# A change to a kernel

A Trainium2 kernel in Tile. Each change is traced through the code before it is run; then its result is given, and at the end why.

## The inputs

From the reference program:

~~~python
D_MODEL = 1024
BATCH = 1
SEQ = 256
DEPTH = 1
MEM_LEN = 256
HEAD_DIM = 128
ATTN_HEADS = 6
ATTN_KV_HEADS = 2
ATTN_GROUP = ATTN_HEADS // ATTN_KV_HEADS
WINDOW = 128
BLOCK = 128
ROPE_DIM = HEAD_DIM // 4
ROPE_THETA = 500000.0
LRU_WIDTH = 768
LRU_BLOCKS = 6
LRU_BLOCK_W = LRU_WIDTH // LRU_BLOCKS
CONV_WIDTH = 4
CONV_LEFT = CONV_WIDTH // 2
LRU_C = 8.0
MEM_HEADS = 4
N_BRANCH = 3
PEER_HEADS = 8
PEER_KEYS = 128
PEER_EXPERTS = PEER_KEYS * PEER_KEYS
PEER_QDIM = 256
PEER_HALF = PEER_QDIM // 2
PEER_TOPK = 16
PEER_CHUNK = 128
EPS = 1e-6
NEG_INF = -1e30
ATTN_Q_W = ATTN_HEADS * HEAD_DIM
ATTN_KV_W = ATTN_KV_HEADS * HEAD_DIM
MEM_Q_W = MEM_HEADS * HEAD_DIM
GATE_W = N_BRANCH * D_MODEL
IN_W = ATTN_Q_W + 2 * ATTN_KV_W + 2 * LRU_WIDTH + MEM_Q_W + GATE_W
DEPTH_2 = 2
N_MIXERS = 2
D_FF = 4 * D_MODEL
RMS_EPS = 1e-6
NEG_INF_2 = -1e30
GDN_HEADS = D_MODEL // 128
GDN_DK = 128
GDN_DV = 128
GDN_CONV = 5
GDN_CHUNK = 64
GDN_QKV = GDN_HEADS * (2 * GDN_DK + GDN_DV)
def setup_inputs(seed=0):
    out = dict(first_inputs(seed))
    for name, value in second_inputs(seed + 1).items():
        if name != "x":
            out[name + "_2"] = value
    return out
def setup_inputs(seed=0):
    import zlib
    import numpy as np
    out = dict(_drawn_inputs(seed))
    spreads = {}
    factors = {'g_mix': 2.789,
     'g_mem': 7.456,
     'gate_b': 6.191,
     'attn_sink': 64.0,
     'lru_br': 8.0,
     'lru_bi': 6.516,
     'norm_mix_2': 3.122,
     'norm_final_2': 23.495,
     'rel_bias_2': 50.368,
     'gdn_norm_w_2': 16.45,
     'g_ffn': 8.0,
     'norm_mlp_2': 8.0,
     'dswa_w_in_2': 2.858,
     'dswa_w_out_2': 2.842}
    for name, (base, spread) in spreads.items():
        noise = np.random.default_rng([zlib.crc32(name.encode()), seed]).standard_normal(out[name].shape)
        drawn = base * np.exp(spread * noise) if base else spread * noise
        out[name] = __import__('jax').numpy.asarray(drawn.astype(out[name].dtype))
    for name, factor in factors.items():
        out[name] = (out[name] * factor).astype(out[name].dtype)
    return out
~~~

## The kernel

This version passes the check below. Parts that the changes do not touch are left out, as marked.

~~~python
import math
from contextlib import ExitStack
import numpy as np
import concourse.bass as bass
import concourse.tile as tile
from concourse import mybir
from concourse.masks import make_identity
F32 = mybir.dt.float32
F32R = mybir.dt.float32r
I32 = mybir.dt.int32
U32 = mybir.dt.uint32
BF16 = mybir.dt.bfloat16
# ... lines 13 to 15 left out
PSUM = bass.MemoryType.PSUM
DRAM = bass.MemoryType.DRAM
T = 256
NEG = -1e30
EPS = 1e-6
# ... lines 21 to 32 left out
_COLS = {}
# ... lines 34 to 44 left out
def _lay(inp):
    f = {k: np.asarray(v) for k, v in inp.items()}
    A = {}
# ... lines 48 to 52 left out
    parts, at = [], 0
# ... lines 54 to 135 left out
    tri = np.stack([j[:, None] <= j[None, :], j[:, None] >= j[None, :]], axis=1)
    A["tri"] = np.ascontiguousarray(tri.astype(np.float32))
    lv = []
# ... lines 139 to 145 left out
class Stream:
    def __init__(self, nc, plan, raw, his, los, read, cut, pool):
        self.nc, self.plan, self.raw, self.his, self.los, self.pool = nc, plan, raw, his, los, pool
        self.read, self.cut = read, cut
        self.nr = self.ns = self.nu = 0
        self.r, self.s = {}, {}
# ... lines 152 to 177 left out
class Bg:
    def __init__(self, lanes=1):
        self.q = []
        self.c = 0.0
        self.lanes, self.at = lanes, 0
    def add(self, *gens):
        self.q.extend(gens)
    def one(self):
        while self.q:
            self.at = (self.at + 1) % min(self.lanes, len(self.q))
            try:
                next(self.q[self.at])
                return
            except StopIteration:
                self.q.pop(self.at)
    def step(self, n=1):
        self.c += n
        while self.c >= 1:
            self.c -= 1
            self.one()
# ... lines 198 to 210 stand in the diff
    ctx = ExitStack()
    with ctx:
        const = ctx.enter_context(tc.tile_pool(name="const", bufs=1))
        wraw = ctx.enter_context(tc.tile_pool(name="wraw", bufs=4))
        whi = ctx.enter_context(tc.tile_pool(name="whi", bufs=3))
        wlo = ctx.enter_context(tc.tile_pool(name="wlo", bufs=3))
        res = ctx.enter_context(tc.tile_pool(name="res", bufs=1))
        opr = ctx.enter_context(tc.tile_pool(name="opr", bufs=1))
        sml = ctx.enter_context(tc.tile_pool(name="sml", bufs=2))
        acc_p = ctx.enter_context(tc.tile_pool(name="acc", bufs=4, space=PSUM))
        dram = ctx.enter_context(tc.tile_pool(name="dram", bufs=1, space=DRAM))
        mm_p = ctx.enter_context(tc.tile_pool(name="mm", bufs=2, space=PSUM))
        aux_p = ctx.enter_context(tc.tile_pool(name="aux", bufs=2, space=PSUM))
        plan = []
        def seq(name, n=None, idx=None):
            for i in (idx if idx is not None else range(n)):
                plan.append(((name, i), a[name][i]))
# ... lines 228 to 266 left out
        bg = Bg()
        def mm(o, l, r, start, stop):
            x = PE.matmul(o, l, r, start=start, stop=stop, skip_group_check=True)
            if dbg is not None:
                dbg.append((st.plan[st.nu - 1][0], x.ins.name))
        def split(hi, lo, src, scale=1.0):
# ... lines 273 to 281 left out
        def aux(nm="aux"):
            return aux_p.tile([128, 512], F32, name=nm, tag="aux")
        def gemm_y(key, X, kts=range(8), ps=None, first=True, last=True):
            hi, lo = st.get(key)
            if ps is None:
                ps = mm_p.tile([128, 512], F32, name="mmps", tag="mm")[:, :T]
            kts = list(kts)
            for j, kt in enumerate(kts):
                w = slice(j * 128, (j + 1) * 128)
                mm3(ps, hi[:, w], lo[:, w], X[0][:, kt, :], X[1][:, kt, :],
                    first and j == 0, last and j == len(kts) - 1)
            return ps
        def acc_new():
            return [acc_p.tile([128, 512], F32, name="acc", tag="acc") for _ in range(4)]
        def gemm_k(key, xh, xl, acc, first, last):
            hi, lo = st.get(key)
            for n in range(8):
                w = slice(n * 128, (n + 1) * 128)
                o = acc[n // 2][:, (n % 2) * T:(n % 2) * T + T]
                mm3(o, hi[:, w], lo[:, w], xh, xl, first and n % 2 == 0, last)
        ident = const.tile([128, 128], F32, name="ident")
        make_identity(nc, ident)
        ones = const.tile([128, 128], F32, name="ones")
# ... lines 305 to 309 left out
        def col(name, j=None):
            at, w = _COLS[name]
# ... lines 312 to 348 left out
        with ExitStack() as pa:
            A1 = pa.enter_context(tc.tile_pool(name="A1", bufs=1))
            lp = pa.enter_context(tc.tile_pool(name="lp", bufs=2))
# ... lines 352 to 390 left out
            kf = lp.tile([32, T], F32, name="kf", tag="lb")
# ... lines 392 to 412 left out
            t1, t2, t3, t4 = (A1.tile([128, 12], F32, name=f"spt{i}") for i in range(4))
            V.tensor_scalar(t4, col("lru_lambda"), -1.0, None, op0=ALU.mult)
            softplus(spp, t4, t1, t2, t3)
            V.tensor_scalar(spn, spp, -8.0, None, op0=ALU.mult)
            V.tensor_scalar(spp, spp, 8.0, None, op0=ALU.mult)
            bo = (A1.tile([128, 16, T], F32R, name="bhi"), A1.tile([128, 16, T], F32R, name="blo"))
            def attn(qT, kT, v, vcol, mask, sink, kt, scale):
                sc = acc_p.tile([128, 512], F32, name="sc", tag="acc")
                for b in range(2):
                    mm(sc[:, b * T:(b + 1) * T], qT[:, b * 128:(b + 1) * 128], kT, True, True)
                yield
                s = lp.tile([128, 2, T], F32, name="s", tag="la")
                nm = lp.tile([128, 2], F32, name="nm", tag="nm")
                sm = lp.tile([128, 2], F32, name="sm", tag="sm")
                sc3 = sc.rearrange("p (b k) -> p b k", b=2)
                if mask is not None:
                    V.scalar_tensor_tensor(s, sc3, scale, mask, op0=ALU.mult, op1=ALU.add)
# ... lines 430 to 456 left out
                po = aux("po")
# ... lines 458 to 463 left out
            for n in range(6):
# ... lines 465 to 467 left out
                for j, d in ((0, -2), (1, -1), (3, 1)):
                    lo_, hi_ = max(0, -d), T - max(0, d)
# ... lines 470 to 554 left out
            bg2 = Bg()
# ... lines 556 to 576 left out
            bg2.drain()
            bg.drain()
# ... lines 579 to 622 left out
        with ExitStack() as pb:
# ... lines 624 to 652 left out
            def topk():
# ... lines 654 to 667 left out
                for t in range(2):
                    for q in range(16):
                        sc = sck[:, t * 16 + q, :]
# ... lines 671 to 765 left out
            bg.drain()
# ... lines 767 to 772 left out
            bg.drain()
            bg.add(scatter(1))
            acc = acc_new()
            cq = (opr.tile([128, 8, T], F32R, name="chi", tag="xhi"), opr.tile([128, 8, T], F32R, name="clo", tag="xlo"))
            for c in range(128):
# ... lines 778 to 782 left out
                if c == 63:
                    bg.drain()
# ... lines 785 to 792 left out
        with ExitStack() as pc:
            C1p = pc.enter_context(tc.tile_pool(name="C1", bufs=1))
            cp = pc.enter_context(tc.tile_pool(name="cp", bufs=2))
            gcs = pc.enter_context(tc.tile_pool(name="gcs", bufs=1))
# ... lines 797 to 804 stand in the diff
            V.memset(hsel, 0.0)
            V.memset(hsel[:, 3:4], 1.0)
# ... lines 807 to 813 stand in the diff
                split(hx[0][:, kt, :], hx[1][:, kt, :], xr[:, kt, :], gfm[:, kt:kt + 1])
                sq = cp.tile([128, 2, T], F32, name="sq2", tag="P")
                S.activation(sq[:, 0, :], xr[:, kt, :], AF.Square)
                S.activation(sq[:, 1, :], xr[:, kt, :], AF.Square, scale=col("g_final", kt))
                V.scalar_tensor_tensor(sq[:, 1, :], sq[:, 0, :], EPS, sq[:, 1, :], op0=ALU.mult, op1=ALU.add)
                mm(ssa[:, :], ones, sq.rearrange("p a t -> p (a t)"), kt == 0, kt == 7)
            rc = sml.tile([128, T], F32, name="rc", tag="rstd", bufs=1)
            S.activation(rc, ssa[:, T:], AF.Sqrt, bias=e2[:, 0:1], scale=1.0 / 1024)
            V.reciprocal(rc, rc)
# ... lines 823 to 841 stand in the diff
                ea = q[:, 4, 0]
                p = aux("abT")
                for t in range(2):
# ... lines 845 to 875 stand in the diff
                    V.tensor_mul(x, ps, rc)
                    S.activation(y, x, AF.Copy, scale=col("gdn_conv", 2 * 24 + base))
                    for j in (0, 1, 3, 4):
                        d = j - 2
# ... lines 880 to 888 stand in the diff
                for t in range(2):
                    w = slice(t * 128, (t + 1) * 128)
                    PE.transpose(p[:, w], kf[:, h, w], ident)
                    mm(p[:, T + t * 128:T + (t + 1) * 128], kf[:, h, w], kf[:, h, w], True, True)
                sq = cp.tile([128, 128], F32, name="ksq", tag="ksq")
                for t in range(2):
                    S.activation(sq, p[:, t * 128:(t + 1) * 128], AF.Square, accum_out=ssk[:, t, h:h + 1])
# ... lines 896 to 935 stand in the diff
                for u, h, t, d in us:
                    V.scalar_tensor_tensor(U[:, u, :], kk[:, h, t, :], rk2b[:, t, d, h:h + 1], D[:, u, :],
# ... lines 938 to 951 stand in the diff
                for b in range(4):
                    w = slice(32 * b, 32 * b + 32)
                    nc.sync.dma_start(out=ud[g, b].rearrange("i d r c -> r (i d) c"), in_=U[w, us, w])
                yield
                if g == 0:
                    Lf, Mf, pr = (kvs[:, i, T:] for i in (4, 5, 6))
                else:
                    Lf, Mf, pr = (kk[:, i].rearrange("p t k -> p (t k)") for i in range(3))
                L, M = (q.rearrange("p (r c) -> p r c", c=16) for q in (Lf, Mf))
                def part(q, d, s_):
                    w = slice(16 * s_, 16 * s_ + 16)
                    return q[:, :, d, w, w].rearrange("b i r c -> (b i) r c")
                for d in range(2):
                    for s_ in range(2):
                        at = 64 * d + 32 * s_
# ... lines 967 to 972 left out
                for i in range(1, 16):
                    q = pr[:, :i * i].rearrange("p (c j) -> p c j", j=i)
                    V.tensor_tensor(q, M[:, 0:i, 0:i].rearrange("p j c -> p c j"),
                                    L[:, i, None, 0:i].to_broadcast([128, i, i]), op=ALU.mult)
                    V.tensor_reduce(M[:, i, 0:i], q, axis=AX.X, op=ALU.add)
# ... lines 978 to 1053 stand in the diff
                    w = slice(t * 128, (t + 1) * 128)
                    mm(p[:, w], kf[:, h, w], qf[:, h, w], True, True)
                for t in range(2):
                    for d in range(2):
                        u = (h * 2 + t) * 2 + d
                        V.scalar_tensor_tensor(D[:, u, :], p[:, t * 128:(t + 1) * 128], rk[:, t, h:h + 1], D[:, u, :],
# ... lines 1060 to 1108 stand in the diff
                    s1 = cp.tile([128, 2, T], F32, name="s1", tag="P")
                    S.activation(s1[:, 0, :], oT[h], AF.Square)
                    S.activation(s1[:, 1, :], qf[:, h, :], AF.Square, scale=128 * math.sqrt(EPS))
                    V.tensor_add(s1[:, 0, :], s1[:, 0, :], s1[:, 1, :])
                    mm(pn[:4, :T], hsel[:, 3 - i:7 - i], s1[:, 0, :], i == 0, i == 3)
                S.activation(onorm, pn[:4, :T], AF.Sqrt, scale=1.0 / 128, bias=e2[:4, 2:3])
                V.reciprocal(onorm, onorm)
                yield
                for q in range(2):
                    ps = aux("of")
                    for j in range(2):
                        i = 2 * q + j
                        h = 4 * g + i
                        mm(ps[:, j * T:(j + 1) * T], ident[:4, i:i + 1].to_broadcast([4, 128]), onorm, True, True)
                        V.tensor_mul(oT[h], oT[h], ps[:, j * T:(j + 1) * T])
# ... lines 1124 to 1158 stand in the diff
                    p = aux("vT")
                    for t in range(2):
                        PE.transpose(p[:, t * 128:(t + 1) * 128], vf[:, t * 128:(t + 1) * 128], ident)
# ... lines 1162 to 1196 stand in the diff
                split(yh[0][:, h, :], yh[1][:, h, :], oT[h])
                gemm_k(("g_out", h), yh[0][:, h, :], yh[1][:, h, :], acc, h == 0, h == 7)
                if h == 0:
                    xr = res.tile([128, 8, T], F32, name="xr", tag="x")
# ... lines 1201 to 1208 left out
        def mlp(i):
# ... lines 1210 to 1212 left out
            r2 = rstd_of(ss[:, :T], 1024)
            V.tensor_mul(r2, r2, r2)
            acc = acc_new()
            with tc.tile_pool(name="mp", bufs=3) as mp:
# ... lines 1217 to 1235 left out
        with ExitStack() as pd:
            D1 = pd.enter_context(tc.tile_pool(name="D1", bufs=1))
            dp = pd.enter_context(tc.tile_pool(name="dp", bufs=2))
# ... lines 1239 to 1254 left out
            b0 = bd[:, :]
# ... lines 1256 to 1272 left out
            kd_ = D1.tile([128, 9, T], F32, name="kd")
# ... lines 1274 to 1279 left out
            for hp in range(3):
                pouts = None
                sP = {}
                for e in range(2):
                    hd = 2 * hp + e
                    s = dp.tile([128, 3, 2, T], F32, name="s", tag="s")
                    mx = dp.tile([128, 3, 2], F32, name="mx", tag="mx")
                    for g in range(3):
                        h = 6 * g + hd
                        bt = dp.tile([128, 2, T], F32, name="bt", tag="bt", bufs=3)
                        nc.gpsimd.dma_start(out=bt, in_=bass.AP(tensor=b0.tensor, offset=b0.offset + h * 512,
                                                               ap=[[1, 128], [128, 2], [1, 256]]))
                        n, o = h // 2, 64 * (h % 2)
                        sc = acc_p.tile([128, 512], F32, name="dsc", tag="acc")
                        for b in range(2):
                            mm(sc[:, b * T:(b + 1) * T], qd[o:o + 64, n, b * 128:(b + 1) * 128], kd_[o:o + 64, n, :], True, True)
                        V.scalar_tensor_tensor(s[:, g], sc.rearrange("p (b k) -> p b k", b=2), 0.125, bt,
                                               op0=ALU.mult, op1=ALU.add)
                    V.tensor_reduce(mx, s, axis=AX.X, op=ALU.max, negate=False)
                    nm = dp.tile([128, 3, 2], F32, name="nm", tag="nm")
                    V.tensor_scalar(nm, mx, -1.0, None, op0=ALU.mult)
# ... lines 1301 to 1304 left out
                    M = dp.tile([128, 2], F32, name="M", tag="M")
# ... lines 1306 to 1316 left out
                for g in range(3):
                    po = mm_p.tile([128, 512], F32, name="dpo", tag="mm")
# ... lines 1319 to 1330 left out
            acc = acc_new()
# ... lines 1332 to 1364 left out
~~~

## The check

Each version is built for the chip and then run in the instruction-level simulator with its race detector on. The run must end, and the outputs must be finite and agree with the reference within bounds. A version can fail by a data race, a semaphore race, a deadlock, NaN or inf, wrong values, a read of memory that it has not written, or a refusal by the build. The simulator fills memory that was never written with NaN and refuses most reads of bytes that still belong to an earlier tile. Tile gives a tile its slot at its first write; tiles of one tag take their slots in the order in which the code first writes them, while other ready work may be reordered; a deadlock over slots is found when the kernel is built.

## Change 1, to the kernel above

~~~diff
--- before.py
+++ after.py
@@ -198,13 +198,49 @@
     def drain(self):
         while self.q:
             self.one()
-DPOOL = True
+class Tasks:
+    def __init__(self, done, lanes=1):
+        self.ps = None
+        self.q, self.live, self.done, self.lanes, self.at, self.c = [], [], done, lanes, 0, 0.0
+    def add(self, name, after, gen):
+        self.q.append((name, after, gen))
+    def one(self):
+        while len(self.live) < self.lanes:
+            r = next((t for t in self.q if self.done.issuperset(t[1])), None)
+            if r is None:
+                break
+            self.q.remove(r)
+            if self.ps is not None:
+                p = self.ps.pop(0)
+                r = (r[0], p, r[2](*p))
+            self.live.append(r)
+        if not self.live:
+            return False
+        self.at = (self.at + 1) % len(self.live)
+        t = self.live[self.at]
+        try:
+            next(t[2])
+        except StopIteration:
+            self.done.add(t[0])
+            if self.ps is not None:
+                self.ps.append(t[1])
+            self.live.remove(t)
+            self.at -= 1
+        return True
+    def step(self, n=1):
+        self.c += n
+        while self.c >= 1:
+            self.c -= 1
+            self.one()
 HP = 100
 READ = 4
 POOLED = lambda name, i: name in ("g_ab", "g_k", "g_q", "g_v", "g_z")
 PC = 1024
-GDN_ORDER = "kkkkkkkkzzzzqqqqvvvvqqqqvvvvzzzz"
-P = dict(k=(1, 1, 0), z=(2, 2, 1), q=(2, 2, 1), v=(2, 2, 2))
+GDN_ORDER = "kkkkkkkkqqqqvvvvqqqqvvvvzzzzzzzz"
+KTANH = True
+P = dict(k=(1.2, 1, 1, 0, 0, 0), q=(1, 1, 2, 1, 2, 0), v=(1, 1, 2, 1, 2, 0), z=(1, 1, 2, 1, 3, 1))
+QE = "V"
+ULG = False
 def build(tc, a, out, stop=None, dbg=None):
     nc = tc.nc
     V, S, PE, G = nc.vector, nc.scalar, nc.tensor, nc.gpsimd
@@ -797,8 +833,13 @@
             hx = (opr.tile([128, 8, T], F32R, name="ghi", tag="xhi"), opr.tile([128, 8, T], F32R, name="glo", tag="xlo"))
             tri = gcs.tile([128, 2, 128], F32, name="tri")
             nc.gpsimd.dma_start(out=tri, in_=a["tri"])
-            dmask = gcs.tile([128, 2, 128], F32, name="dmask")
+            past = gcs.tile([128, 2, 128], F32, name="past")
+            for d in range(2):
+                V.tensor_sub(past[:, d, :], tri[:, 1 - d, :], ident)
+            dmask = gcs.tile([128, 2, 128], BF16, name="dmask")
             V.tensor_scalar(dmask, tri, -1.0, -NEG, op0=ALU.add, op1=ALU.mult)
+            identb = gcs.tile([128, 128], BF16, name="identb")
+            V.tensor_copy(identb, ident)
             lmask = gcs.tile([128, 1, 128], F32, name="lmask")
             nc.gpsimd.dma_start(out=lmask, in_=a["lmask"])
             hsel = gcs.tile([128, 8], F32, name="hsel")
@@ -807,7 +848,7 @@
             gfm = gcs.tile([128, 8], F32, name="gfm")
             V.tensor_mul(gfm, col("g_final"), col("norm_mix0"))
             e2 = gcs.tile([128, 4], F32, name="e2")
-            for j, v in enumerate((EPS * EPS, EPS, 128 * EPS * EPS, 0.0)):
+            for j, v in enumerate((EPS * EPS, 4 * EPS, 128 * EPS * EPS, 0.0)):
                 V.memset(e2[:, j:j + 1], v)
             ssa = aux("ssa")
             for kt in range(8):
@@ -823,19 +864,17 @@
             r1 = rstd_of(ssa[:, :T], 1024, name="rstdm")
             xsp = dram.tile([128, 8, T], F32, name="xsp")
             nc.gpsimd.dma_start(out=xsp, in_=xr)
-            zsp = dram.tile([128, 8, T], F32, name="zsp")
             kf, qf = (C1p.tile([128, 8, T], F32, name=n) for n in ("kf", "qf"))
             kv = C1p.tile([128, 8, 4, 128], F32, name="kv")
-            gbc = C1p.tile([128, 16, T], F32, name="gbc")
+            eg = C1p.tile([128, 8, T], F32, name="eg")
+            zs = C1p.tile([128, 8, T], F32, name="zs")
             U = C1p.tile([128, 32, 128], F32, name="U")
             D = C1p.tile([128, 32, 128], F32, name="D")
             ps = gemm_y(("g_ab", 0), hx)
             kvs = kv.rearrange("p h f c -> p h (f c)")
             ab = kvs[:32, 4, T:]
             V.tensor_mul(ab, ps[:32], rc[:32])
-            gcol = gcs.tile([128, 2, 4, 8], F32, name="gcol")
-            grow = kvs[:8, 6:8, T:]
-            gd = dram.tile([16, T], F32, name="gd")
+            beta, rk2b, brk, neg, kd = (gcs.tile([128, 2, 2, 8], F32, name=f"cw{i}") for i in range(5))
             def decay():
                 q = kvs[:, 5, T:].rearrange("p (i t r) -> p i t r", i=8, t=2)
                 xg, t1, t2, t3 = (q[:, i] for i in range(4))
@@ -845,31 +884,38 @@
                     PE.transpose(p[:, t * 32:(t + 1) * 32], ab[:, t * 128:(t + 1) * 128], ident[:32, :32])
                 pv = p[:, :64].rearrange("p (t r) -> p t r", t=2)
                 V.tensor_tensor(xg, pv[:, :, 0:16], col("gdn_ab")[:, None, 16:32].to_broadcast([128, 2, 16]), op=ALU.add)
-                beta = gcol[:, :, 2:4, :].rearrange("p t b h -> p t (b h)")
-                S.activation(beta, pv[:, :, 16:32], AF.Tanh, scale=0.5)
+                S.activation(beta.rearrange("p t b h -> p t (b h)"), pv[:, :, 16:32], AF.Tanh, scale=0.5)
                 V.tensor_scalar(beta, beta, 0.5, 0.5, op0=ALU.mult, op1=ALU.add)
                 softplus(xg, xg, t1, t2, t3)
                 S.activation(ea, col("gdn_ab")[:, 0:16], AF.Exp)
                 V.scalar_tensor_tensor(xg, xg, -1.0, ea[:, None, :].to_broadcast([128, 2, 16]), op0=ALU.mult, op1=ALU.mult)
-                p = aux("gcum")
-                for d in range(2):
+                yield
+                p = aux("gsum")
+                for i, (m, dst) in enumerate(((tri, neg), (past, kd))):
                     for t in range(2):
-                        mm(p[:8, d * T + t * 128:d * T + (t + 1) * 128], xg[:, t, 8 * d:8 * d + 8], tri[:, d, :], True, True)
-                S.activation(grow, p[:8].rearrange("p (d t) -> p d t", d=2), AF.Copy)
-                nc.gpsimd.dma_start(out=gd.rearrange("(d h) t -> h d t", d=2), in_=grow)
-                p = aux("gcc")
-                for t in range(2):
+                        for d in range(2):
+                            o = (i * 2 + t) * 16 + 8 * d
+                            mm(p[:, o:o + 8], m[:, d, :], xg[:, t, 8 * d:8 * d + 8], True, True)
+                    S.activation(dst, p[:, 32 * i:32 * i + 32].rearrange("p (t d h) -> p t d h", t=2, d=2), AF.Exp)
+                V.tensor_scalar(neg, neg, -1.0, None, op0=ALU.mult)
+                yield
+                for h in range(8):
+                    r = cp.tile([128, 2, 2, 128], F32, name="gr", tag="P")
+                    xh = xg.rearrange("p t (d h) -> p t d h", d=2)[:, :, :, h]
+                    V.tensor_tensor(r, tri[:, None, :, :].to_broadcast([128, 2, 2, 128]),
+                                    xh[:, :, :, None].to_broadcast([128, 2, 2, 128]), op=ALU.mult)
+                    p = aux("gd")
+                    pv = p.rearrange("p (t d i) -> p t d i", t=2, d=2)
                     for d in range(2):
-                        o = t * 16 + 8 * d
-                        mm(p[:, o:o + 8], tri[:, d, :], xg[:, t, 8 * d:8 * d + 8], True, True)
-                V.tensor_copy(gcol[:, :, 0:2, :], p[:, :32].rearrange("p (t b h) -> p t b h", t=2, b=2))
-                g0 = gd[:, :]
-                for d in range(2):
-                    nc.gpsimd.dma_start(out=gbc[:, 8 * d:8 * d + 8, :],
-                                        in_=bass.AP(tensor=g0.tensor, offset=g0.offset + 8 * d * T, ap=[[0, 128], [1, 8 * T]])
-                                        .rearrange("p (h t) -> p h t", h=8))
-                yield
-            def conv(ps, base, dst):
+                        mm(pv[:, :, d, :], past[:, d, :], r[:, :, d, :], d == 0, False)
+                    for d in range(2):
+                        mm(pv[:, :, d, :], identb, dmask[:, d, None, :].to_broadcast([128, 2, 128]), False, d == 1)
+                    S.activation(D[:, 4 * h:4 * h + 4, :], p.rearrange("p (u c) -> p u c", u=4), AF.Exp)
+                    p = aux("ge")
+                    mm(p[:, :T], ones, r.rearrange("p t d i -> p (t d i)")[:, 128:384], True, True)
+                    S.activation(eg[:, h, :], p[:, :T], AF.Exp)
+                    yield
+            def conv(ps, base, dst, tanh=False):
                 x = cp.tile([128, T], F32, name="cx", tag="cx")
                 y = cp.tile([128, T], F32, name="cy", tag="cy")
                 with tc.high_priority(HP):
@@ -880,9 +926,12 @@
                         lo_, hi_ = max(0, -d), T - max(0, d)
                         V.scalar_tensor_tensor(y[:, lo_:hi_], x[:, lo_ + d:hi_ + d], col("gdn_conv", j * 24 + base), y[:, lo_:hi_],
                                                op0=ALU.mult, op1=ALU.add)
-                    S.activation(dst, y, AF.Silu)
+                    if tanh:
+                        S.activation(x, y, AF.Tanh, scale=0.5)
+                        V.scalar_tensor_tensor(dst, x, 1.0, y, op0=ALU.add, op1=ALU.mult)
+                    else:
+                        S.activation(dst, y, AF.Silu)
             ssk = gcs.tile([128, 2, 8], F32, name="ssk")
-            cw = [gcs.tile([128, 2, 2, 8], F32, name=f"cw{i}") for i in range(5)]
             nk, rk = (gcs.tile([128, 2, 8], F32, name=n) for n in ("nk", "rk"))
             def kstage(h):
                 p = aux("kT")
@@ -896,40 +945,14 @@
                 S.activation(kv[:, h, 0:2, :], p[:, :T].rearrange("p (t k) -> p t k", t=2), AF.Copy)
                 S.activation(kk[:, h], p[:, T:].rearrange("p (t k) -> p t k", t=2), AF.Copy)
                 yield
-            rk2b, brk, neg, kd, glc = cw
-            def decays():
-                E = G if DPOOL else V
-                Dv = D.rearrange("p (h t d) c -> p h t d c", t=2, d=2)
-                for g in range(2):
-                    hs = slice(4 * g, 4 * g + 4)
-                    for t in range(2):
-                        for d in range(2):
-                            E.tensor_tensor(Dv[:, hs, t, d], gbc[:, 8 * d + 4 * g:8 * d + 4 * g + 4, t * 128:(t + 1) * 128],
-                                            dmask[:, d, None, :].to_broadcast([128, 4, 128]), op=ALU.add)
-                ngc = gcs.tile([128, 2, 2, 8], F32, name="ngc")
-                V.tensor_scalar(ngc, gcol[:, :, 0:2, :], -1.0, None, op0=ALU.mult)
-                for t in range(2):
-                    V.tensor_copy(glc[:, t, 0, :], gbc[:, 0:8, t * 128 + 127])
-                    V.tensor_copy(glc[:, t, 1, :], gbc[:, 8:16, t * 128])
-                V.tensor_tensor(kd, glc, gcol[:, :, 0:2, :], op=ALU.subtract)
-                x = S.activation(kd, kd, AF.Exp)
-                for src, dst in ((gcol[:, :, 0:2, :], neg), (gbc[:, 0:8, 128:256],) * 2, (gbc[:, 8:16, 0:128],) * 2):
-                    with tc.issue_after(x.ins):
-                        x = S.activation(dst, src, AF.Exp)
-                for h in range(8):
-                    for t in range(2):
-                        for d in range(2):
-                            with tc.issue_after(x.ins):
-                                x = S.activation(Dv[:, h, t, d], Dv[:, h, t, d], AF.Exp, bias=ngc[:, t, d, h:h + 1])
-                V.tensor_scalar(neg, neg, -1.0, None, op0=ALU.mult)
-                yield
-            def columns():
-                S.activation(nk, ssk, AF.Sqrt, bias=e2[:, 1:2])
-                V.reciprocal(rk, nk)
-                rkb = rk[:, :, None, :].to_broadcast([128, 2, 2, 8])
-                V.tensor_tensor(brk, gcol[:, :, 2:4, :], rkb, op=ALU.mult)
-                V.tensor_tensor(rk2b, brk, rkb, op=ALU.mult)
-                V.tensor_tensor(kd, kd, rkb, op=ALU.mult)
+            def columns(g):
+                hs = slice(4 * g, 4 * g + 4)
+                S.activation(nk[:, :, hs], ssk[:, :, hs], AF.Sqrt, bias=e2[:, 1:2])
+                V.reciprocal(rk[:, :, hs], nk[:, :, hs])
+                rkb = rk[:, :, None, hs].to_broadcast([128, 2, 2, 4])
+                V.tensor_tensor(brk[:, :, :, hs], beta[:, :, :, hs], rkb, op=ALU.mult)
+                V.tensor_tensor(rk2b[:, :, :, hs], brk[:, :, :, hs], rkb, op=ALU.mult)
+                V.tensor_tensor(kd[:, :, :, hs], kd[:, :, :, hs], rkb, op=ALU.mult)
                 yield
             def ustage(g):
                 us = [((h * 2 + t) * 2 + d, h, t, d) for h in range(4 * g, 4 * g + 4) for t in range(2) for d in range(2)]
@@ -938,14 +961,14 @@
                                            op0=ALU.mult, op1=ALU.mult)
                     if u % 8 == 7:
                         yield
-            X = C1p.tile([128, 32, 128], F32, name="X")
-            Y = C1p.tile([128, 32, 128], F32, name="Y")
+            XY = C1p.tile([128, 16, 2, 2, 128], F32, name="XY")
             ud = dram.tile([2, 4, 8, 2, 32, 32], F32, name="ud")
-            xyd = dram.tile([2, 2, 4, 8, 2, 32, 32], F32, name="xyd")
+            xyd = dram.tile([2, 4, 8, 2, 2, 32, 32], F32, name="xyd")
             def zeros():
-                G.memset(X, 0.0)
-                nc.sync.dma_start(out=xyd.rearrange("g q b i d r c -> (g q b i) (d r c)"), in_=X[:, 0:16, :])
-                G.memset(Y, 0.0)
+                G.memset(XY[:, 0:8], 0.0)
+                nc.sync.dma_start(out=xyd.rearrange("g b i q e r c -> (g b i q) (e r c)"),
+                                  in_=XY[:, 0:4].rearrange("p s x e c -> p (s x e c)"))
+                G.memset(XY[:, 8:16], 0.0)
                 yield
             def blocks(g):
                 us = slice(16 * g, 16 * g + 16)
@@ -978,76 +1001,68 @@
                     if i % 5 == 0:
                         yield
                 V.tensor_copy(L, M.rearrange("p r c -> p c r"))
+                to = xyd[g].rearrange("b i q e r c -> q b i e r c")
                 for d in range(2):
                     for s_ in range(2):
                         at = 64 * d + 32 * s_
-                        nc.sync.dma_start(out=part(xyd[g, d], d, s_), in_=M[at:at + 32])
-                        nc.sync.dma_start(out=part(xyd[g, 1 - d], d, s_), in_=L[at:at + 32])
-                yield
-                for q, dst in enumerate((X, Y)):
-                    for b in range(4):
-                        w = slice(32 * b, 32 * b + 32)
-                        nc.sync.dma_start(out=dst[w, us, w], in_=xyd[g, q, b].rearrange("i d r c -> r (i d) c"))
-                yield
-            def accps(nm):
-                return acc_p.tile([128, 512], F32, name=nm, tag="acc")
-            zt = [C1p.tile([128, 4, 128], F32, name=f"zt{i}") for i in range(2)]
-            for z in zt:
-                G.memset(z, 0.0)
-            def off(lv, d, lower):
-                b = 32 << (lv - 1)
-                for r in range(0, 128, 2 * b):
-                    lo_, hi_ = slice(r, r + b), slice(r + b, r + 2 * b)
-                    yield (hi_, lo_) if lower else (lo_, hi_)
-            def level(h, lv):
-                u0 = 4 * h
-                Xh, Yh, Uh = (q[:, u0:u0 + 4, :] for q in (X, Y, U))
-                pz = accps("pz")
-                p4 = lambda q: q.rearrange("p (u c) -> p u c", u=4)
-                if lv == 0:
-                    ul = cp.tile([128, 4, 128], F32, name="ul", tag="P")
-                    V.tensor_tensor(ul, Uh, lmask[:, 0:1, :].to_broadcast([128, 4, 128]), op=ALU.mult)
-                else:
-                    ul = Uh
-                for u in range(4):
-                    mm(pz[:, u * 128:(u + 1) * 128], ul[:, u, :], Xh[:, u, :], True, True)
-                yield
-                if lv == 0:
-                    z = cp.tile([128, 4, 128], F32, name="z", tag="Q")
-                    S.activation(z, p4(pz), AF.Copy)
-                else:
-                    z = zt[lv - 1]
-                    for d in range(2):
-                        for r, c in off(lv, d, d == 0):
-                            S.activation(z[r, d::2, c], p4(pz)[r, d::2, c], AF.Copy)
-                if lv < 2:
-                    px = accps("px")
-                    for u in range(4):
-                        mm(px[:, u * 128:(u + 1) * 128], Yh[:, u, :], z[:, u, :], True, True)
-                py = accps("py")
-                for u in range(4):
-                    mm(py[:, u * 128:(u + 1) * 128], z[:, u, :], Yh[:, u, :], True, True)
-                if lv == 0:
-                    V.tensor_sub(Xh, Xh, p4(px))
-                    V.tensor_sub(Yh, Yh, p4(py))
-                else:
-                    for d in range(2):
-                        if lv < 2:
-                            for r, c in off(lv, d, d == 0):
-                                S.activation(Xh[r, d::2, c], p4(px)[r, d::2, c], AF.Copy, scale=-1.0)
-                        for r, c in off(lv, d, d == 1):
-                            S.activation(Yh[r, d::2, c], p4(py)[r, d::2, c], AF.Copy, scale=-1.0)
-                yield
-            def levels(hs):
-                for lv in range(3):
-                    gens = [level(h, lv) for h in hs]
-                    while gens:
-                        for g in list(gens):
-                            try:
-                                next(g)
-                            except StopIteration:
-                                gens.remove(g)
-                        yield
+                        nc.sync.dma_start(out=part(to[d], 0, s_), in_=M[at:at + 32])
+                        nc.sync.dma_start(out=part(to[1 - d], 1, s_), in_=L[at:at + 32])
+                yield
+                for b in range(4):
+                    w = slice(32 * b, 32 * b + 32)
+                    nc.sync.dma_start(out=XY[w, 8 * g:8 * g + 8, :, :, w].rearrange("p s x e c -> p (s x e) c"),
+                                      in_=xyd[g, b].rearrange("i q e r c -> r (i q e) c"))
+                yield
+            z0 = C1p.tile([128, 4, 2, 128], F32, name="z0")
+            G.memset(z0, 0.0)
+            def levels(hp, A, B):
+                xy = XY[:, 4 * hp:4 * hp + 4]
+                Xs = lambda s_, d: xy[:, s_, 0, d, :]
+                Ys = lambda s_, d: xy[:, s_, 1, 1 - d, :]
+                Us = lambda s_, d: U[:, 8 * hp + 2 * s_ + d, :]
+                sd = [(s_, d) for s_ in range(4) for d in range(2)]
+                alt = lambda q, e: q.rearrange("p (n s b) -> p s n b", s=2, b=16)[:, e]
+                alt3 = lambda q, e: q.rearrange("p u (n s b) -> p s u n b", s=2, b=16)[:, e]
+                ul = [cp.tile([128, 4, 128], F32, name="ul", tag="P") for _ in range(2)]
+                for i in range(2):
+                    (G if ULG else V).tensor_tensor(ul[i], U[:, 8 * hp + 4 * i:8 * hp + 4 * i + 4, :],
+                                                    lmask[:, 0:1, :].to_broadcast([128, 4, 128]), op=ALU.mult)
+                pz = A.rearrange("p (d s c) -> p d s c", d=2, s=4)
+                for s_, d in sd:
+                    mm(pz[:, d, s_, :], ul[s_ // 2][:, s_ % 2 * 2 + d, :], alt(Xs(s_, d), d), True, True)
+                yield
+                for d in range(2):
+                    S.activation(alt3(z0[:, :, d, :], d), pz[:, d].rearrange("p s (n b) -> p s n b", b=16), AF.Copy)
+                pe = [q.rearrange("p (s x c) -> p s x c", s=4, x=2) for q in (B, A)]
+                for e in range(2):
+                    for s_ in range(4):
+                        mm(pe[e][:, s_, 0, :], Ys(s_, e), alt(z0[:, s_, e, :], e), True, True)
+                        mm(pe[e][:, s_, 1, :], z0[:, s_, 1 - e, :], alt(Ys(s_, 1 - e), e), True, True)
+                for e in range(2):
+                    q = alt3(xy[:, :, :, e, :].rearrange("p s x c -> p (s x) c"), e)
+                    V.tensor_sub(q, q, pe[e].rearrange("p s x (n b) -> p (s x) n b", b=16))
+                yield
+                for lv, b, p in ((1, 32, B), (2, 64, A)):
+                    at = [slice(r, r + b) for r in range(0, 128, b)]
+                    side = lambda i: 1 - i % 2
+                    pz = p[:, :4 * b].rearrange("p (s c) -> p s c", s=4)
+                    for s_ in range(4):
+                        for i, r in enumerate(at):
+                            c, d = at[i ^ 1], side(i)
+                            mm(pz[r, s_, :], Us(s_, d)[c, r], Xs(s_, d)[c, c], True, True)
+                    yield
+                    z = cp.tile([128, 4, b], F32, name="z", tag=f"z{lv}")
+                    S.activation(z, pz, AF.Copy)
+                    py = p[:, 256:].rearrange("p (s x c) -> p s x c", s=4, c=b)
+                    for s_ in range(4):
+                        for i, r in enumerate(at):
+                            c, d = at[i ^ 1], side(i)
+                            if lv == 1:
+                                mm(py[r, s_, 0, :], Ys(s_, d)[r, r], z[r, s_, :], True, True)
+                            mm(py[c, s_, 2 - lv, :], z[r, s_, :], Ys(s_, d)[r, r], True, True)
+                    for i, r in enumerate(at):
+                        S.activation(xy[r, :, lv - 1:, i % 2 ^ 1, at[i ^ 1]], py[r], AF.Copy, scale=-1.0)
+                    yield
             def intra(h):
                 p = aux("kq")
                 for t in range(2):
@@ -1060,49 +1075,49 @@
                                                op0=ALU.mult, op1=ALU.mult)
                 yield
             oT = [D[:, 4 * h:4 * h + 2, :].rearrange("p u c -> p (u c)") for h in range(8)]
-            def rec(h, second):
+            def rec(h, pvo, pS):
                 un = lambda t, d: (h * 2 + t) * 2 + d
-                st_, vn = (X[:, 4 * h + 2 * i:4 * h + 2 * i + 2, :] for i in range(2))
+                st_, vn = (XY[:, 2 * h + i, 0, :, :] for i in range(2))
+                Yh = lambda t, d: XY[:, 2 * h + t, 1, 1 - d, :]
                 kdc, r2 = (U[:, 4 * h + 2 * i:4 * h + 2 * i + 2, :] for i in range(2))
                 v2 = kdc
-                qe = [gbc[:, 8 * d + h, (1 - d) * 128:(2 - d) * 128] for d in range(2)]
-                pv = accps("pv")
+                qe = [eg[:, h, (1 - d) * 128:(2 - d) * 128] for d in range(2)]
+                pv, po = pvo[:, :T], pvo[:, T:]
                 for d in range(2):
-                    mm(pv[:, d * 128:(d + 1) * 128], Y[:, un(d, d), :], kv[:, h, 2 + d, :], True, True)
+                    mm(pv[:, d * 128:(d + 1) * 128], Yh(d, d), kv[:, h, 2 + d, :], True, True)
                 for d in range(2):
                     S.activation(vn[:, d, :], pv[:, d * 128:(d + 1) * 128], AF.Copy, scale=brk[:, d, d, h:h + 1])
                     V.tensor_scalar(kdc[:, d, :], kv[:, h, d, :], kd[:, d, d, h:h + 1], None, op0=ALU.mult)
-                    V.tensor_mul(qe[d], qe[d], qf[:, h, (1 - d) * 128:(2 - d) * 128])
-                yield
-                pS = second("pS")
+                    (G if QE == "G" else V).tensor_mul(qe[d], qe[d], qf[:, h, (1 - d) * 128:(2 - d) * 128])
+                yield
                 for d in range(2):
                     mm(pS[:, d * 128:(d + 1) * 128], kdc[:, d, :], vn[:, d, :], True, True)
-                po = aux("po")
                 for d in range(2):
                     mm(po[:, d * 128:(d + 1) * 128], vn[:, d, :], D[:, un(d, d), :], d == 0, False)
                 S.activation(st_, pS[:, :T].rearrange("p (d c) -> p d c", d=2), AF.Copy)
                 yield
                 for d in range(2):
                     t2 = 1 - d
-                    mm(pv[:, T + d * 128:T + (d + 1) * 128], kf[:, h, t2 * 128:(t2 + 1) * 128], st_[:, d, :], True, True)
+                    mm(pS[:, T + d * 128:T + (d + 1) * 128], kf[:, h, t2 * 128:(t2 + 1) * 128], st_[:, d, :], True, True)
                 for d in range(2):
                     t2 = 1 - d
                     mm(po[:, t2 * 128:(t2 + 1) * 128], st_[:, d, :], qe[d], False, False)
-                    V.scalar_tensor_tensor(r2[:, d, :], pv[:, T + d * 128:T + (d + 1) * 128], neg[:, t2, d, h:h + 1],
+                    V.scalar_tensor_tensor(r2[:, d, :], pS[:, T + d * 128:T + (d + 1) * 128], neg[:, t2, d, h:h + 1],
                                            kv[:, h, 2 + t2, :], op0=ALU.mult, op1=ALU.add)
                 yield
                 for d in range(2):
                     t2 = 1 - d
-                    mm(pS[:, T + d * 128:T + (d + 1) * 128], Y[:, un(t2, d), :], r2[:, d, :], True, True)
-                    S.activation(v2[:, d, :], pS[:, T + d * 128:T + (d + 1) * 128], AF.Copy, scale=brk[:, t2, d, h:h + 1])
+                    mm(pS[:, d * 128:(d + 1) * 128], Yh(t2, d), r2[:, d, :], True, True)
+                    S.activation(v2[:, d, :], pS[:, d * 128:(d + 1) * 128], AF.Copy, scale=brk[:, t2, d, h:h + 1])
                 yield
                 for d in range(2):
                     t2 = 1 - d
                     mm(po[:, t2 * 128:(t2 + 1) * 128], v2[:, d, :], D[:, un(t2, d), :], False, d == 1)
-                V.tensor_copy(oT[h], po[:, :T])
+                V.tensor_copy(oT[h], po)
                 yield
             onorm = gcs.tile([4, T], F32, name="onorm")
             def finish(g):
+                S.activation(zs[:, 4 * g:4 * g + 4], zs[:, 4 * g:4 * g + 4], AF.Silu)
                 pn = aux("on")
                 for i in range(4):
                     h = 4 * g + i
@@ -1124,35 +1139,37 @@
                         V.scalar_tensor_tensor(oT[h], oT[h], col("gdn_norm"), zs[:, h, :], op0=ALU.mult, op1=ALU.mult)
                 yield
             done = set()
-            def mark(gen, name):
-                yield from gen
-                done.add(name)
-            def after(gen, *names):
-                while not done.issuperset(names):
-                    yield
-                yield from gen
-            bg.add(decay())
-            bg.drain()
+            ac = acc_new()
+            bgd, bgk, bgb, bgi, bgh, bge = tasks = [Tasks(done, n) for n in (1, 1, 2, 1, 0, 1)]
+            bgh.ps, bgh.lanes = [(ac[0], ac[1]), (ac[2], ac[3])], 2
+            bgd.add("decay", (), decay())
+            bgd.step(2)
             kk = res.tile([128, 8, 2, 128], F32, name="kk", tag="x")
-            bg.add(decays(), zeros())
-            bg.step(2)
-            bg2, bg3, bg4 = Bg(), Bg(lanes=8), Bg(lanes=2)
+            bgd.add("zeros", (), zeros())
+            for g in range(2):
+                hs = range(4 * g, 4 * g + 4)
+                for h in hs:
+                    bgk.add(f"s{h}", (f"k{h}",), kstage(h))
+                bgk.add(f"c{g}", [f"s{h}" for h in hs] + ["decay"], columns(g))
+                bgk.add(f"u{g}", (f"c{g}",), ustage(g))
+                bgb.add(f"b{g}", (f"u{g}", "zeros"), blocks(g))
+                for h in hs:
+                    bgi.add(f"i{h}", (f"u{g}", f"q{h}"), intra(h))
+                for i in (2 * g, 2 * g + 1):
+                    bgh.add(f"l{i}", (f"b{g}",), lambda *p, i=i: levels(i, *p))
+                for h in hs:
+                    bgh.add(f"r{h}", (f"l{h // 2}", f"i{h}", f"v{h}"), lambda *p, h=h: rec(h, *p))
+                bge.add(f"f{g}", [f"r{h}" for h in hs] + [f"z{h}" for h in hs], finish(g))
             for c, h in gorder:
                 if c == "v":
-                    bg.drain()
-                    if h == 4:
-                        bg2.drain()
+                    while not done.issuperset([f"c{h // 4}"] + ["b0"] * (h > 3)):
+                        for b in tasks:
+                            b.one()
                 ps = gemm_y(("g_" + c, h), hx)
                 if c == "k":
-                    conv(ps, 8 + h, kf[:, h, :])
-                    bg.add(kstage(h))
-                    if h == 7:
-                        bg.add(columns(), mark(ustage(0), "u0"), mark(ustage(1), "u1"))
-                        bg2.add(*[mark(after(blocks(g), f"u{g}"), f"b{g}") for g in range(2)])
-                        bg4.add(*[after(levels((i, i + 1)), "b0") for i in (0, 2)])
+                    conv(ps, 8 + h, kf[:, h, :], KTANH)
                 elif c == "q":
                     conv(ps, h, qf[:, h, :])
-                    bg3.add(after(intra(h), f"u{h // 4}"))
                 elif c == "v":
                     vf = cp.tile([128, T], F32, name="vf", tag="vf")
                     conv(ps, 16 + h, vf)
@@ -1162,35 +1179,13 @@
                     for t in range(2):
                         S.activation(kv[:, h, 2 + t, :], p[:, t * 128:(t + 1) * 128], AF.Copy, scale=nk[:, t, h:h + 1])
                 else:
-                    z = cp.tile([128, T], F32, name="zx", tag="cx")
-                    with tc.high_priority():
-                        V.tensor_mul(z, ps, rc)
-                    y = cp.tile([128, T], F32, name="zy", tag="cy")
-                    S.activation(y, z, AF.Silu)
-                    nc.sync.dma_start(out=zsp[:, h, :], in_=y)
-                for b, n in zip((bg, bg2, bg4), P[c]):
+                    with tc.high_priority(HP):
+                        V.tensor_mul(zs[:, h, :], ps, rc)
+                done.add(f"{c}{h}")
+                for b, n in zip(tasks, P[c]):
                     b.step(n)
-                bg3.step(1)
-            bg.drain()
-            bg2.drain()
-            bg3.drain()
-            bg4.drain()
-            zs = res.tile([128, 8, T], F32, name="zs", tag="x")
-            nc.gpsimd.dma_start(out=zs, in_=zsp)
-            R = Bg(lanes=2)
-            R.add(*[rec(h, accps) for h in range(4)])
-            R.drain()
-            bg.add(levels((4, 5)), levels((6, 7)))
-            bg2.add(finish(0))
-            bg.step(4)
-            bg2.drain()
-            bg.drain()
-            mmps = lambda nm: mm_p.tile([128, 512], F32, name=nm, tag="mm")
-            R = Bg(lanes=4)
-            R.add(*[rec(h, mmps) for h in range(4, 8)])
-            R.drain()
-            bg.add(finish(1))
-            bg.drain()
+            while any([b.one() for b in tasks]):
+                pass
             acc = acc_new()
             yh = (opr.tile([128, 8, T], F32R, name="yhi", tag="xhi"), opr.tile([128, 8, T], F32R, name="ylo", tag="xlo"))
             for h in range(8):
~~~

### Trace

1. Hunks in order.
- H1: `Tasks` replaces `DPOOL`; the order becomes k×8, q×4, v×4, q×4, v×4, z×8; flags `KTANH`, `QE`, `ULG`.
- H2: new `past` (F32) and `identb` (BF16), pool `gcs`; `dmask` becomes BF16.
- H3: `e2[:, 1]` becomes `4 * EPS`.
- H4: `zsp`, `gbc`, `gcol`, `gd` go; `eg`, `zs` in `C1p`; `beta, rk2b, brk, neg, kd` in `gcs`.
- H5: `decay` forms `neg`, `kd`, `D`, `eg` by matmuls into `aux` tiles; `r` has tag "P"; `conv` gains `tanh`.
- H6: tanh form of Silu for k.
- H7: `decays` goes; `columns(g)` per group.
- H8: `X`, `Y` merge into `XY [128,16,2,2,128]`; `xyd` reordered; `zeros` rewritten.
- H9: `blocks` DMAs reindexed; `levels(hp, A, B)` rewritten; `z0`; tags "z1", "z2".
- H10: `rec(h, pvo, pS)` takes given banks; Silu moves to `finish`.
- H11: task lists; `ac = acc_new()` held as two pairs.
- H12: z written into `zs`; final drain loop.

2. Is `A` viewed legally? `acc_new` gives `[128, 512]` F32 tiles. `pz = A.rearrange("p (d s c) -> p d s c", d=2, s=4)` gives c = 64. The moving operand `alt(Xs, d)` is `[128, 4, 16]`, 64 columns. `pe` likewise has c = 64. These agree.
Level 1: b = 32, `pz` = 128 columns, `py` = 256 columns with x = 2; writes x = 0 and `2 - lv` = 1; destination `xy[r, :, 0:, e, c]` is `[32, 4, 2, 32]`. Level 2: b = 64, `pz` = 256 columns, `py` x = 1, but `2 - lv` = 0 fits; destination `xy[r, :, 1:, ...]` is `[64, 4, 1, 64]`. Shapes close.

3. Level 1 matmuls and PE tiles. `mm(pz[r, s_, :], Us(s_, d)[c, r], Xs(s_, d)[c, c], True, True)` with `at` = 0:32, 32:64, 64:96, 96:128.
- i = 0: operands on partitions 32:64, output 0:32.
- i = 1: operands 0:32, output 32:64.
- i = 2: operands 96:128, output 64:96.
- i = 3: operands 64:96, output 96:128.
Four row tiles write one bank, each in its own quadrant; for every `s_`, quadrant i is written only from row tile i^1. Starts at 0/32/64/96 are legal tile positions by the Trainium skill, "TensorE: Matmul & The Clock Gate". No quadrant has two row tiles here, but the bank has four.

4. The `py` matmuls at level 1, bank `B`:
`mm(py[r, s_, 0, :], Ys(s_, d)[r, r], z[r, s_, :], True, True)`
`mm(py[c, s_, 2 - lv, :], z[r, s_, :], Ys(s_, d)[r, r], True, True)`
- i = 0: row tile 0 writes quadrant 0 (columns 256:288), then quadrant 1 (288:320).
- i = 1: row tile 32 writes quadrant 1 (256:288), then quadrant 0 (288:320).
- i = 2, 3: row tiles 64 and 96 share quadrants 2 and 3 the same way.
- s_ = 3, i = 1: row tile 32 writes quadrant 1 (448:480) directly after row tile 0 wrote quadrant 1 (480:512).
Do different row tiles write the same bank × quadrant with nothing between them? The second matmul of i = 0 and the first of i = 1 are adjacent on the PE queue, both 32×32 tiles, both in quadrant 1 of `B`. Neither reads the other's output, and all inputs (`z`, `xy`) are ready after one `S.activation(z, pz, AF.Copy)`. Tile gives two PE instructions queue order only. The Trainium skill, "PSUM — Partial Sum Buffer", states that different row tiles may not access one bank at the same time, that software must synchronise them, and that two such writes of one tiling mode into one bank × quadrant raise the collision error at 4 or more fp32 columns; these have 32. Matmuls start and end in order, but tiles in different row groups overlap in flight. `skip_group_check=True` adds no wait. The old `level` used full 128-row matmuls, so this conflict is new. It occurs in every `levels` task, first in "l0".

5. Level 2: for `pz`, rows 64:128 write partitions 0:64 and rows 0:64 write 64:128; `py[c]` likewise by `r`. Row tiles share bank `A` but adjacent ones fall on different quadrants. This comes later than step 4.

6. Accumulation bits in `decay`. `mm(pv[:, :, d, :], past[:, d, :], r[:, :, d, :], d == 0, False)`: d = 0 clears the bank's bits and writes columns 0:128, 256:384; d = 1 finds clear bits and overwrites 128:256, 384:512; the two `identb` matmuls add. Both of their operands are BF16, and -1e30 is within its range. All 512 columns are written before the Exp. `gsum` writes columns 0:32 then 32:64, each read after writing. `r[...][:, 128:384]` is (t0, d1) then (t1, d0), matching `qe[d]` at `(1 - d) * 128`: d = 1 takes 0:128.

7. Bits in `rec`. `pv` (start set) and `po` share `pvo`. Both `pv` matmuls precede `po`'s `d == 0` start, and no later start hits `pvo`, since the third stage moved to `pS`. d = 1 overwrites 384:512; later matmuls add. The pair returns to `self.ps` only at `StopIteration`, so no other task clears it.

8. `z0` is zeroed once; each task rewrites the same alternating columns. Two lanes share it, but the write and its readers sit between the same two yields, so traced order holds. `ul` takes both "P" slots and releases them in one stage.

9. First writes. `zeros` writes all `XY`; the DMA moves 128 rows of 2·32·32 = 2048 elements, equal to 4·2·2·128. It follows "decay" in the one-lane list and `b{g}` waits on it. `decay` needs 8 more steps plus one to finish; `P["k"][0]` = 1.2 over 8 trips gives 9, so "decay" is done at k7, ahead of `c0`. `v{h}` loops until `c{h//4}`, so `nk` is written; h > 3 waits for "b0", which frees `kvs[:, 4:7, T:]`. Group 1 scratch in `kk[:, 0:3]` follows `u1`, after `u0`. `finish` waits on its four `z{h}`.

10. Scale of k. `(tanh(y/2) + 1)·y` = 2·silu(y); `ssk` grows by 4, bias `4 * EPS`, so `nk` doubles and `rk` halves. `rk2b·kk`, `kd·k`, `rk·kq` and `brk·nk` are unchanged; `neg·(k·S) + nk·v` doubles on both terms and `brk` halves it.

11. Slots and space. `ac` takes all four "acc" slots; no other "acc" tile is written until the final `acc_new()`, traced after all tasks end. `xr` (tag "x") is released after the `xsp` DMA, as before. SBUF: `gbc` 16 KiB becomes `eg` + `zs` 16 KiB; `X` + `Y` equals `XY`; `zt` equals `z0`; tags "z1", "z2" add 3 KiB, `past` 1 KiB, and "Q" may go. The total cannot be formed. The `ud` reads of lines 967 to 972 are left out.

12. Weighing. Shapes, first writes, bits and slots close on printed lines. The fault found is step 4: adjacent matmuls from row tiles 0 and 32 into quadrant 1 of bank `B`, with no wait, on every schedule. A refusal at build of the small-tile matmuls and a wrong index in the new `XY` layout rank below it, as no printed line shows either. The forecast is a PSUM bank conflict in "l0".

Verdict before the run: it fails with a data race (chance of passing: 30 in 100).

### Result

The version failed with a data race.

~~~text
PsumBankConflict: PSUM bank conflict (core 0): PE WRITE(acc_14886) and the earlier PE WRITE(acc_14886) both use PSUM bank 0, partitions 32-63, and nothing orders them: the earlier instruction is PE instruction #12614 and engine PE is only synchronized with PE instructions through #12612. PSUM collision: two Tensor Engine matmuls from different row tiles (stationary operands at SBUF partitions 0 and 32, tiling mode 32x32) write the same PSUM bank quadrant (partitions 32-63 and 32-63) without ordering. The PE array runs different row tiles of one tiling mode concurrently; on trn2 this is NRT error 1004 (PSUM_COLLISION) at 4 or more fp32 columns per matmul and silently wrong sums at 1-2 columns.
Prior Instruction I-16090 :  PE Matmult out=[dt.float32@acc_14886_set+16672:[[512, 32], [1, 32]]] in=[dt.float32@XY_14877_set+2304:[[8192, 32], [1, 32]], dt.float32@z_16087_set:[[128, 32], [1, 32]]] start_tensor_calc=True stop_tensor_calc=True tile_size=(32, 32) tile_position=(0, 32) 
Current Instruction I-16091 :  PE Matmult out=[dt.float32@acc_14886_set+16640:[[512, 32], [1, 32]]] in=[dt.float32@z_16087_set+4096:[[128, 32], [1, 32]], dt.float32@XY_14877_set+264608:[[8192, 32], [1, 32]]] start_tensor_calc=True stop_tensor_calc=True tile_size=(32, 32) tile_position=(32, 32) 
~~~

## Trying a fix

Step 4 found it: partitions 32-63 are quadrant 1 of `B`, offsets 16672 and 16640 are columns 288 and 256, and tile positions (0, 32) and (32, 32) are its two row tiles. The two halves of level 1's `py` need separate banks.

~~~diff
--- before.py
+++ after.py
@@ -1043,5 +1043,5 @@
                     V.tensor_sub(q, q, pe[e].rearrange("p s x (n b) -> p (s x) n b", b=16))
                 yield
-                for lv, b, p in ((1, 32, B), (2, 64, A)):
+                for lv, b, p, o in ((1, 32, B, A), (2, 64, A, B)):
                     at = [slice(r, r + b) for r in range(0, 128, b)]
                     side = lambda i: 1 - i % 2
@@ -1054,13 +1054,14 @@
                     z = cp.tile([128, 4, b], F32, name="z", tag=f"z{lv}")
                     S.activation(z, pz, AF.Copy)
-                    py = p[:, 256:].rearrange("p (s x c) -> p s x c", s=4, c=b)
+                    py = [w[:, 256:256 + 4 * b].rearrange("p (s c) -> p s c", s=4) for w in (o, p)]
                     for s_ in range(4):
                         for i, r in enumerate(at):
                             c, d = at[i ^ 1], side(i)
                             if lv == 1:
-                                mm(py[r, s_, 0, :], Ys(s_, d)[r, r], z[r, s_, :], True, True)
-                            mm(py[c, s_, 2 - lv, :], z[r, s_, :], Ys(s_, d)[r, r], True, True)
+                                mm(py[0][r, s_, :], Ys(s_, d)[r, r], z[r, s_, :], True, True)
+                            mm(py[1][c, s_, :], z[r, s_, :], Ys(s_, d)[r, r], True, True)
                     for i, r in enumerate(at):
-                        S.activation(xy[r, :, lv - 1:, i % 2 ^ 1, at[i ^ 1]], py[r], AF.Copy, scale=-1.0)
+                        for x in range(lv - 1, 2):
+                            S.activation(xy[r, :, x, i % 2 ^ 1, at[i ^ 1]], py[x][r], AF.Copy, scale=-1.0)
                     yield
             def intra(h):
~~~

At level 1 row tile r now writes quadrant r only in `A` and its partner's quadrant only in `B`, as `pz` does there. `A` is free once level 0's subtraction has read it, and level 2 waits for the copies. No tile or slot is added; four more ScalarE copies per task are. The widths, 128 and 256 columns from 256, fit. The remaining risk is a fault in the later, unrun stages, such as wrong values. Chance of passing: 77 in 100.

The patched version passed the check.

The run confirms that separate banks for the two halves of level 1's `py` cure the fault, and that no other fault in the change stops the check; the patched version was not run on a chip. The patch adds no wait of its own. It gives up one copy per quadrant: level 1 now needs two. No other printed place shows the same slip.

## Why change 1 failed

The rule stands in the message and in the Trainium skill, "PSUM — Partial Sum Buffer": different row tiles of one tiling mode may not write one bank × quadrant unordered. With 32 columns a chip would raise error 1004. The old `level` used full 128-row matmuls, so it had no second row tile.

Row tiles still share a bank across quadrants. The AWS guide quoted on that page forbids this per bank, while the message checks per quadrant; on a chip it is not run.

The trace in hindsight. Step 4 decided it, with the right pair, quadrant and columns (288:320, then 256:288).

Step 4's "first in "l0"" and step 12's forecast "in "l0"" are false on the task that is reported. The message's offset 2304 is slot 4 of `XY`, so `hp` = 1, task "l1". With both live and `at` = 0, `(self.at + 1) % len(self.live)` gives 1, so "l1" steps first.

The build accepted the 32×32 matmuls and the space, which settles those doubts of steps 11 and 12. The patched version keeps the cross-quadrant bank sharing of steps 3 and 5, the `XY` layout and the k scale of step 10, and it passed, so the check accepts all three.

Step 9's scratch claims rest partly on left-out lines; step 11's ""Q" may go" was a guess.

To carry over. When full-height matmuls are split into 32-row blocks, list for each PSUM bank and quadrant the operand start partition of every matmul that writes it. Two different start partitions of one tiling mode with no wait or explicit drain that orders them can collide, even at disjoint columns; Tile gives two PE instructions on one bank of one tile only queue order, which is not enough.
